# A change to a kernel

A Trainium2 kernel in raw Bass. Each change is traced through the code before it is run; then its result is given, and at the end why.

## The inputs

From the reference program:

~~~python
D_MODEL = 1024
BATCH = 1
SEQ = 512
DEPTH = 1
DEC_BATCH = 1
DEC_SEQ = 2048
PAST_LEN = 128
HEAD_DIM = 64
N_HEADS = 8
N_KV_HEADS = 2
ATTN_W = N_HEADS * HEAD_DIM
KV_W = N_KV_HEADS * HEAD_DIM
CONV_W = D_MODEL - ATTN_W
CONV_GROUPS = 8
CONV_K = 31
WINDOW = 128
BLOCK = 128
D_FF = 2816
FFN_CONV_K = 3
IN_W = ATTN_W + 2 * KV_W + 2 * CONV_W
NEG_INF = -1e30
kernel_name = "hymba_swa_conformer_convffn_encoder"
_drawn_inputs = setup_inputs
def setup_inputs(seed: int = 0) -> dict:
    key = jax.random.key(seed)
    ks = jax.random.split(key, 20)
    f32 = jnp.float32
    nrm = lambda k, shape, s: jax.random.normal(k, shape, dtype=f32) * s
    L = DEPTH
    return {
        "x_prompt": nrm(ks[0], (BATCH, SEQ, D_MODEL), 1.0),
        "x_sample": nrm(ks[1], (DEC_BATCH, DEC_SEQ, D_MODEL), 1.0),
        "norm1_g": 1.0 + nrm(ks[2], (L, D_MODEL), 0.02),
        "w_in": nrm(ks[3], (L, D_MODEL, IN_W), D_MODEL ** -0.5),
        "q_norm_g": 1.0 + nrm(ks[4], (L, HEAD_DIM), 0.02),
        "k_norm_g": 1.0 + nrm(ks[5], (L, HEAD_DIM), 0.02),
        "attn_sink": nrm(ks[6], (L, N_HEADS), 0.5),
        "conv_dw_w": nrm(ks[7], (L, CONV_K, CONV_W), CONV_K ** -0.5),
        "conv_dw_b": nrm(ks[8], (L, CONV_W), 0.02),
        "conv_ln_g": 1.0 + nrm(ks[9], (L, CONV_W), 0.02),
        "conv_ln_b": nrm(ks[10], (L, CONV_W), 0.02),
        "w_out": nrm(ks[11], (L, D_MODEL, D_MODEL), D_MODEL ** -0.5),
        "norm2_g": 1.0 + nrm(ks[12], (L, D_MODEL), 0.02),
        "ffn_w_gate": nrm(ks[13], (L, D_MODEL, D_FF), D_MODEL ** -0.5),
        "ffn_w_up": nrm(ks[14], (L, D_MODEL, D_FF), D_MODEL ** -0.5),
        "ffn_dw_w": nrm(ks[15], (L, FFN_CONV_K, D_FF), FFN_CONV_K ** -0.5),
        "ffn_dw_b": nrm(ks[16], (L, D_FF), 0.02),
        "ffn_w_down": nrm(ks[17], (L, D_FF, D_MODEL), D_FF ** -0.5),
    }
def setup_inputs(seed=0):
    import zlib
    import numpy as np
    out = dict(_drawn_inputs(seed))
    spreads = {}
    factors = {'norm1_g': 5.109,
     'q_norm_g': 8.0,
     'k_norm_g': 8.0,
     'attn_sink': 4.739,
     'conv_dw_b': 11.722,
     'conv_ln_g': 19.151,
     'conv_ln_b': 17.843,
     'norm2_g': 4.075,
     'ffn_dw_b': 5.963}
    for name, (base, spread) in spreads.items():
        noise = np.random.default_rng([zlib.crc32(name.encode()), seed]).standard_normal(out[name].shape)
        drawn = base * np.exp(spread * noise) if base else spread * noise
        out[name] = __import__('jax').numpy.asarray(drawn.astype(out[name].dtype))
    for name, factor in factors.items():
        out[name] = (out[name] * factor).astype(out[name].dtype)
    return out
~~~

## The kernel

This version passes the check below. Parts that the changes do not touch are left out, as marked.

~~~python
from contextlib import ExitStack
import numpy as np
import concourse.bass as bass
from concourse import mybir
F32 = mybir.dt.float32
F32R = mybir.dt.float32r
ALU = mybir.AluOpType
ACT = mybir.ActivationFunctionType
P = 128
D_MODEL = 1024
PROMPT, SAMPLE = 512, 2048
TOKENS = PROMPT + SAMPLE
HEADS, KV_HEADS, HEAD_DIM = 8, 2, 64
GROUP = HEADS // KV_HEADS
ATTN_W = HEADS * HEAD_DIM
KV_W = KV_HEADS * HEAD_DIM
CONV_W = D_MODEL - ATTN_W
# ... lines 18 to 21 left out
FFN_TAPS = 3
KT = D_MODEL // P
CT = CONV_W // P
FT = D_FF // P
# ... lines 26 to 36 left out
PLAIN, PAIRS = 2, 2
TP = 414
WIDTH = (462, 444)
TC = max(WIDTH)
OUT_COLS = sum(WIDTH) + 2 * TP * PAIRS
assert len(WIDTH) == PLAIN and OUT_COLS > TOKENS
PAD_COLS = OUT_COLS + 2
# ... lines 44 to 50 left out
FH = FT // 2
GU_TILES = 2 * FH
D_TILES = KT * FH // KT
RING = 4
AHEAD = 2
# ... lines 56 to 58 left out
def window_start(w):
    return sum(WIDTH[:w]) + TP * max(w - PLAIN, 0)
def needs_chunk(w):
    col = min(window_start(w + 1) + 1, TOKENS + 1)
    return 0 if col <= PROMPT + 1 else min(CHUNKS - 1, 1 + (col - PROMPT - 2) // TB)
A_HEAD = F_GLU
PHASES = [("A", c, 0, PROJ) for c in range(CHUNKS - 1)]
PHASES += [("A", CHUNKS - 1, 0, A_HEAD), ("O", 0), ("A", CHUNKS - 1, A_HEAD, PROJ)]
PHASES += [("G", 0, 0), ("D", 0, 0), ("O", 1), ("G", 0, 1), ("D", 0, 1), ("O", 2)]
PHASES += [("G", 1, 0), ("D", 1, 0), ("O", 3), ("G", 1, 1), ("O", 4), ("D", 1, 1)]
SLOT = []
START = {}
for _p in PHASES:
    START[_p] = len(SLOT)
    if _p[0] == "A":
        SLOT += [("A", _p[1], f) for f in range(_p[2], _p[3])]
    elif _p[0] == "O":
        SLOT += [("O", _p[1], o) for o in range(KT)]
    elif _p[0] == "G":
        SLOT += [("G", _p[1], _p[2], i // 2, i % 2) for i in range(GU_TILES)]
    else:
        SLOT += [("D", _p[1], _p[2], i) for i in range(D_TILES)]
SLOTS = len(SLOT)
AT_SLOT = {s: n for n, s in enumerate(SLOT)}
OUTPUT = {}
for _n, _s in enumerate(SLOT):
    if _s[0] == "D":
        for _o in range(KT):
            if _o * FH // KT == _s[3]:
# ... lines 88 to 90 left out
OUTPUTS = list(OUTPUT)
A_OUTPUTS = OUTPUT["A", CHUNKS - 1, PROJ - 1] + 1
WEIGHT = [s[2] + (PROJ if s[0] == "O" else 0) if s[0] in "AO" else None for s in SLOT]
# ... lines 94 to 99 stand in the diff
NORM1_AT = {0: (5, 6, 7), 1: (5, 5, 7), 2: (5, 5, 8), 3: (4, 5, 6)}
XS_AT = (2, 6, 7, 9)
EXP_AT = (3, 4, 4, 5)
# ... lines 103 to 133 left out
def norm2_slots(c):
    b = START["O", c] + KT
# ... lines 136 to 138 left out
for _c in range(CHUNKS):
    _b = AT_SLOT["A", _c, 0]
# ... lines 141 to 224 left out
    tile = {"A": 0.4, "O": 1.8, "G": 1.6, "D": 0.6}[kind]
# ... lines 226 to 276 left out
WINDOW_STEPS = [(-7, "sum T1"), (-6, "low B11"), (-6, "sum T2"), (-5, "low T1"), (-5, "sum T3"), (-4, "sum T4"),
# ... lines 278 to 287 left out
for _q in range(PAIRS):
# ... lines 289 to 296 left out
                if _s == 0 and _i > 0 and PASS_OF[_i] != PASS_OF[_i - 1] and _p == DOWN_BEHIND[min(PASS_OF[_i - 1], 1)]:
                    PROD += [("D", _q, PASS_OF[_i - 1], _j) for _j in range(down_parts(PASS_OF[_i - 1]))]
    PROD.append(("P", _q, GROUPS - 1, 4))
# ... lines 300 to 306 stand in the diff
ALL_GROUPS = GROUPS * PAIRS
def at(gi, p):
    return AT_PROD["P", gi // GROUPS, gi % GROUPS, p]
# ... lines 310 to 320 left out
for _gi in range(ALL_GROUPS):
    for _e, _p in enumerate((1, 5, 6)):
        ACT_AT[at(_gi, _p) + 1].append(("copy", _gi, _e))
    for _x, _p in enumerate((2, 3, 7)):
        DVE_AT[at(_gi, _p) + 1].append(("add", _gi, _x))
# ... lines 326 to 329 left out
for _gi in range(1, ALL_GROUPS):
    _b = at(_gi - 1, 2) - 2
    for _i, _s in enumerate(SUM_ORDER):
        DVE_AT[_b + _i].append(("sum", _gi, _s))
# ... lines 334 to 407 left out
def encoder_layer(nc, x, x_tok, w_in, w_out, w_ffn, w_down, w_pass, params, consts, y):
    with ExitStack() as ctx:
# ... lines 410 to 416 left out
        x2_d = dram("x2_scratch", (KT, P, PAD_COLS))
# ... lines 418 to 423 left out
        def sem(name):
            return ctx.enter_context(nc.semaphore(name))
# ... lines 426 to 451 left out
        wlo, whi = [t[:, 0] for t in wboth], [t[:, 1] for t in wboth]
# ... lines 453 to 464 left out
        R_Y = R_MID + max(up(4 * FH * 2 * M_PITCH), H + 2 * 4 * TB + H)
# ... lines 466 to 474 left out
        yb, = run(R_Y, ("yb", [P, KT, TC], F32))
# ... lines 476 to 507 left out
        S, qt, win = [s0, s1], [q0, q1], [win0, win1]
# ... lines 509 to 535 left out
        w_offset = dict(zip([("A", 0, a) for a in ("A11", "S1", "A12", "S3")] + [("A22", 0), ("A", 0, "S2"), ("A", 0, "S4")], w_first))
        w_offset.update(zip([("A", 1, a) for a in ("A11", "S1", "S2", "A12", "S4", "S3")] + [("A22", 1), ("A22", 2)] +
# ... lines 538 to 547 left out
        def part_key(gi, a):
            if a == "A22":
                return "A22", gi % 3
            return "A", gi % 2, "S3" if a == "A21" else a
# ... lines 552 to 558 left out
        s_par = sem("params_loaded")
        s_set = sem("constants_set")
        s_zst = sem("pads_stored")
# ... lines 562 to 567 stand in the diff
        s_const = sem("tables_loaded")
        s_x0 = [sem(f"first_x_loaded{p}") for p in range(PIECES)]
        s_x0q = sem("first_x_squared")
# ... lines 571 to 601 left out
        s_l = {k: sem(f"ln_{k}") for k in ("added", "sum", "mean", "centred", "squared", "sq_added", "var", "log",
                                           "scale", "scaled", "swish", "hi", "lo")}
# ... lines 604 to 633 left out
        s_x2st = sem("x2_stored")
# ... lines 635 to 641 left out
        s_c3 = sem("ffn_conv_ready")
        s_sl = sem("ffn_swish_ready")
# ... lines 644 to 650 stand in the diff
        s2_t = sem("pair_window_summed")
        s2_w = [[sem(f"row{r}_parts_loaded{i}") for i in range(2)] for r in range(2)]
# ... lines 653 to 670 left out
        def gu_index(w, h, i):
            return FT * w + FH * h + i
        def d_index(w, h, o):
            return KT * (2 * w + h) + o
        def d_tile(w, h, o):
# ... lines 676 to 694 stand in the diff
                        sp.wait_ge(s_wst[n % RING], 16 * STORED[n - RING])
                if SPLIT[n]:
                    sp.dma_start(wraw[n % RING][:], weight_source(n)).then_inc(s_rw[n % RING], 16)
                else:
                    sp.dma_start(wboth[n % RING][:].bitcast(F32), split_d[WEIGHT[n]]).then_inc(s_rw[n % RING], 16)
# ... lines 700 to 713 left out
            def load_cat(c, half):
                if c == 0:
                    sp.wait_ge(s_used, AT_SLOT["A", CHUNKS - 1, 0])
                else:
                    sp.wait_ge(s_used, START["O", c - 1] + KT)
# ... lines 719 to 726 left out
            def load_residual(c):
                sp.wait_ge(s_used, START["O", c])
# ... lines 729 to 735 left out
            def load_window(w, p):
# ... lines 737 to 743 left out
                else:
                    sp.wait_ge(s_used, START["G", w - 1, 1] + GU_TILES)
                sp.dma_start(hw_raw[:, PK * p:PK * (p + 1), 0:WIDTH[w] + 2],
                             h2_d.rearrange("k p n -> p k n")[:, PK * p:PK * (p + 1), window_start(w):window_start(w + 1) + 2]) \
                  .then_inc(s_hw[p], 16)
            def load_y(w, o):
# ... lines 750 to 756 stand in the diff
                sp.wait_ge(s_h2st, x2_stores(needs_chunk(w)))
                if q == 0:
                    if b in ("B11", "B21"):
                        sp.wait_ge(s_used, START["O", CHUNKS - 1] + KT)
# ... lines 761 to 765 left out
                sp.dma_start(b_raw[b][:], h2_d.rearrange("k p n -> p k n")[:, half:half + KH,
                                                                           window_start(w):window_start(w) + TQ]) \
                  .then_inc(s_hw[B_LOADED.index(b)], 16)
            def load_part(gi, a):
# ... lines 770 to 779 left out
                sp.dma_start(p_raw[part_key(gi, a)][:], w_ffn[2 * f + gi % 2][:, half:half + KH, :]) \
                  .then_inc(s2_w[a in ("A21", "A22")][gi % 2], 16)
            def load_down(d):
# ... lines 783 to 787 left out
                sp.dma_start(p_raw["D", d % DOWN_RING][:], w_pass[d % (len(DOWNS) // PAIRS)]).then_inc(s_rw[d % DOWN_RING], 16)
            def load_pair_y(q, i):
                if q > 0:
                    sp.wait_ge(s_yst[i], 16 * (PLAIN + KT * q))
                else:
                    for o in range(KT):
                        sp.wait_ge(s_yst[o], 16 * PLAIN)
                w = PLAIN + 2 * q + i
                sp.wait_ge(s_x2st, x2_stores(needs_chunk(w)))
                sp.dma_start(yb2[i][:], x2_d.rearrange("k p n -> p k n")[:, :, 1 + window_start(w):1 + window_start(w) + TP]) \
                  .then_inc(s_yl[i], 16)
# ... lines 799 to 801 left out
            def store_last_y(i, o):
                w = PLAIN + 2 * (PAIRS - 1) + i
                sp.wait_ge(s_y, Y_PLAIN + pair_output(PAIRS - 1, i, o) + 1)
                sp.dma_start(y[o, :, window_start(w):window_start(w) + TP], yb2[i][:, o, :]).then_inc(s_ylast, 16)
# ... lines 806 to 832 left out
            for n in range(SLOTS):
# ... lines 834 to 840 left out
                if s[0] == "A" and s[1] + 1 < CHUNKS:
# ... lines 842 to 851 left out
                if n == START["G", 0, 0] - 4:
                    for p in range(PIECES):
                        load_window(0, p)
                if s[0] == "D" and s[2] == 1 and s[1] + 1 < PLAIN and 1 <= s[3] < 1 + PIECES:
                    load_window(s[1] + 1, s[3] - 1)
                if s[0] == "G" and s[2] == 0 and s[4] == 1 and 1 <= s[3] < 1 + KT:
                    load_y(s[1], s[3] - 1)
                for c in range(CHUNKS):
                    if n == START["O", c] - 4:
                        load_cat(c, 1)
                    if n == START["O", c] - (6 if c else 3):
                        load_cat(c, 0)
                    if n + 1 == START["O", c]:
# ... lines 865 to 885 left out
                for i in (1, 0):
                    store_last_y(i, o)
# ... lines 888 to 895 stand in the diff
                dst = k_d if m == 0 else q_d[m - 1]
                pool.dma_start(dst[:, TB * c:TB * (c + 1)], qk[m]).then_inc(s_qst[m], 16)
# ... lines 898 to 947 left out
            def store_x2(c, o):
                pool.wait_ge(s_x2, KT * c + o + 1)
                pool.dma_start(x2_d[o, :, padded(c):padded(c) + TB], x2[c][:, o, :]).then_inc(s_x2st, 16)
# ... lines 951 to 953 left out
            def store_y(w, o):
                pool.wait_ge(s_y, d_index(w, 1, o) + 1)
                pool.dma_start(y[o, :, window_start(w):window_start(w + 1)], yb[:, o, 0:WIDTH[w]]).then_inc(s_yst[o], 16)
# ... lines 957 to 964 stand in the diff
                        store_u(c, (f - F_GLU) // 2)
                if before[0] == "O":
# ... lines 967 to 990 left out
            def store_pair_y(q, i, o):
                n = pair_output(q, i, o)
                w = PLAIN + 2 * q + i
                pool.wait_ge(s_y, Y_PLAIN + n + 1)
                pool.dma_start(y[o, :, window_start(w):window_start(w) + TP], yb2[i][:, o, :]).then_inc(s_yst[i], 16)
# ... lines 996 to 999 left out
            for o in range(KT):
                pool.wait_ge(s_yst[o], 16 * PLAIN)
            for i in range(2):
                pool.wait_ge(s_yst[i], 16 * (PLAIN + KT * (PAIRS - 1)))
# ... lines 1004 to 1014 stand in the diff
                act.wait_ge(s_xt[B % 2], 16 * (B // 2 + 1))
                if b == 0 and c >= 3:
# ... lines 1017 to 1019 left out
            def token_root(c):
# ... lines 1021 to 1023 left out
                nc.scalar.activation(t_rt[c % 2][:], t_ss[c % 2][:], ACT.Sqrt, bias=eps[:, 0:1],
                                     scale=1.0 / D_MODEL).then_inc(s_trt, 1)
            def scale_copy(c):
# ... lines 1027 to 1029 left out
                nc.scalar.activation(rs1[:], bank[SHARE][:], ACT.Copy).then_inc(s_shared, 1)
            def first_squares(p):
                nc.scalar.activation(x0_sq[p][:], x0[:, PK * p:PK * (p + 1), :], ACT.Square).then_inc(s_x0q, 1)
            def first_high(p):
                act.wait_ge(s_x0[p], 16)
                for k in range(PK * p, PK * (p + 1)):
                    hi = nc.scalar.activation(h_hi[0][:, k, :], x0[:, k, :], ACT.Copy, scale=col("g1", k))
                hi.then_inc(s_hhi, 1)
            def first_scale():
                act.wait_ge(s_x0m, 1)
                nc.scalar.activation(rs0[:], bank[A_MISC][:], ACT.Ln, bias=eps[:, 0:1],
                                     scale=1.0 / D_MODEL).then_inc(s_rs1, 1)
                act.wait_ge(s_rs1, 1)
                nc.scalar.activation(rs0[:], rs0[:], ACT.Exp, scale=-0.5).then_inc(s_rs1, 1)
            def h_high(c, p):
                act.wait_ge(s_hf, KT * (c - 1) + PK * (p + 1))
                if c >= 2:
                    act.wait_ge(s_used, AT_SLOT["A", c - 2, PROJ - 1] + 1)
                nc.scalar.activation(h_hi[c % 2][:, PK * p:PK * (p + 1), :], xs[(PIECES * (c - 1) + p) % 2][:], ACT.Copy) \
                  .then_inc(s_hhi, 1)
            def qk_square(c, m):
                act.wait_ge(s_used, AT_SLOT["A", c, m] + 1)
# ... lines 1052 to 1061 left out
                src = bank[out_bank(OUTPUT["A", c, m])]
# ... lines 1063 to 1065 left out
                else:
                    nc.scalar.activation(qk[m], src[:], ACT.Copy).then_inc(s_qc, 1)
                nc.scalar.activation(q_sq[m][:], src[:], ACT.Square).then_inc(s_qs, 1)
            def qk_root(c):
# ... lines 1070 to 1072 left out
                nc.scalar.activation(q_root[:], bank[A_MISC][:], ACT.Sqrt, bias=eps[:, 0:1], scale=1.0 / HEAD_DIM).then_inc(s_qrt, 1)
            def qk_high(c):
                act.wait_ge(s_qri, c + 1)
                nc.scalar.activation(q_hi[:], q_inv[:], ACT.Copy, scale=slope[:, C_SIGN:C_SIGN + 1]).then_inc(s_qis, 1)
            def v_copy(c):
                act.wait_ge(s_used, AT_SLOT["A", c, F_V] + 1)
                if c > 0:
                    act.wait_ge(s_vt, c)
                nc.scalar.activation(v_raw[:], bank[out_bank(OUTPUT["A", c, F_V])][:], ACT.Copy).then_inc(s_vr, 1)
            def v_out(c):
# ... lines 1083 to 1085 left out
                nc.scalar.activation(vb[:], bank[SHARE][:], ACT.Copy).then_inc(s_shared, 1)
            def sigmoid(c, j):
                f = F_GLU + 2 * j
                act.wait_ge(s_used, AT_SLOT["A", c, f] + 1)
# ... lines 1090 to 1096 left out
                nc.scalar.activation(sig[j % 2][:], src[:], ACT.Tanh, scale=0.5).then_inc(s_sig, 1)
            def k_high(c):
                if c == 0:
                    act.wait_ge(s_qn, 1)
                    nc.scalar.activation(kw_hi[:, P:P + TB], qk[0], ACT.Copy).then_inc(s_ahq, 1)
# ... lines 1102 to 1104 left out
                nc.scalar.activation(kw_hi[:, P * n0:P * n1], kw[:, P * n0:P * n1], ACT.Copy).then_inc(s_ahq, 1)
            def attn_q_high(N):
# ... lines 1107 to 1113 left out
                nc.scalar.activation(qt_hi[:], src, ACT.Copy).then_inc(s_ahq, 1)
            def exps(N, t):
# ... lines 1116 to 1119 left out
                for g in range(KV_HEADS):
                    s_ = S[g][:, t, P * ks[0]:P * (ks[-1] + 1)]
                    at = KV_HEADS * t + g
                    nc.scalar.activation(s_, s_, ACT.Exp, bias=nm4[N % 2][:, at:at + 1],
                                         scale=2.0 ** -(GROUP * g + t + 1),
# ... lines 1125 to 1128 left out
            def normalise(N, g):
                act.wait_ge(s_ri, N + 1)
                ks = block_of(N)[2]
                for t in range(GROUP):
                    p_ = S[g][:, t, P * ks[0]:P * (ks[-1] + 1)]
                    at = KV_HEADS * t + g
                    nc.scalar.activation(p_, p_, ACT.Copy, scale=ri4[N % 2][:, at:at + 1]).then_inc(s_p, 1)
# ... lines 1136 to 1141 left out
            def attn_high(N):
# ... lines 1143 to 1145 left out
                nc.scalar.activation(ah[:].bitcast(F32R), bank[SHARE][:].rearrange("p (t q) -> p t q", t=AT),
                                     ACT.Copy).then_inc(s_ahi, 1)
            def ln_mean(c):
                act.wait_ge(s_l["sum"], c + 1)
# ... lines 1150 to 1152 left out
                nc.scalar.activation(ln_st[:], bank[SHARE][:], ACT.Copy, scale=1.0 / CONV_W).then_inc(s_shared, 1)
# ... lines 1154 to 1164 left out
            def ln_scale(c):
                act.wait_ge(s_l["var"], c + 1)
                act.wait_ge(s_l["centred"], c + 1)
                nc.scalar.activation(ln_st[:], bank[SHARE][:], ACT.Ln, bias=eps[:, 1:2],
                                     scale=1.0 / CONV_W).then_inc(s_shared, 1)
                act.wait_ge(s_shared, SHARED["ln_var", c])
                nc.scalar.activation(ln_st[:], ln_st[:], ACT.Exp, scale=-0.5).then_inc(s_l["scale"], 1)
            def ln_swish(c, j):
                act.wait_ge(s_l["scaled"], c + 1)
                nc.scalar.activation(cc[:, j, :], cc[:, j, :], ACT.Silu, bias=col("ln_b", j),
                                     scale=col("ln_g", j)).then_inc(s_l["swish"], 1)
# ... lines 1176 to 1182 left out
                nc.scalar.activation(ln_out[j % 2][0][:].bitcast(F32R), cc[:, j, :], ACT.Copy).then_inc(s_l["hi"], 1)
# ... lines 1184 to 1191 left out
            def norm2_scale(c):
# ... lines 1193 to 1195 left out
                nc.scalar.activation(n2_rs[:], bank[SHARE][:], ACT.Ln, bias=eps[:, 0:1],
                                     scale=1.0 / D_MODEL).then_inc(s_shared, 1)
                act.wait_ge(s_shared, SHARED["norm2", c])
                nc.scalar.activation(n2_rs[:], n2_rs[:], ACT.Exp, scale=-0.5).then_inc(s_n2s, 1)
            def window_high(w, p):
                act.wait_ge(s_hw[p], 16 * (w + 1))
                part = (slice(None), slice(PK * p, PK * (p + 1)), slice(0, WIDTH[w] + 2))
                nc.scalar.activation(hw_hi[part], hw_raw[part], ACT.Copy).then_inc(s_hwhi, 1)
            def gate_copy(w, h, i):
                J = gu_index(w, h, i)
                act.wait_ge(s_used, START["G", w, h] + 2 * i + 1)
# ... lines 1207 to 1215 left out
                nc.scalar.activation(cv[J % 2][:, 0:WIDTH[w]], src[:, 0:WIDTH[w]], ACT.Copy, scale=col("ffn_w", FFN_TAPS * f)).then_inc(s_c1, 1)
                nc.scalar.activation(gb[J % 2][:, 0:WIDTH[w] + 2], src[:, 0:WIDTH[w] + 2], ACT.Copy).then_inc(s_gb, 1)
            def swish(w, h, i):
# ... lines 1219 to 1221 left out
                nc.scalar.activation(t, t, ACT.Silu, bias=col("ffn_b", FH * h + i)).then_inc(s_sl, 1)
            def mid_high(w, h, i):
# ... lines 1224 to 1229 left out
                nc.scalar.activation(mid[:, i, 0, 0:WIDTH[w]], cv[J % 2][:, 0:WIDTH[w]], ACT.Copy).then_inc(s_mhi, 1)
            def part_high(k):
# ... lines 1232 to 1236 left out
                if t[0] == "D":
                    d = DOWN_AT[k]
                    act.wait_ge(s_rw[d % DOWN_RING], 16 * (TILES_IN[d % DOWN_RING] + d // DOWN_RING + 1))
# ... lines 1240 to 1245 left out
                nc.scalar.activation(p_hi[k % HI_RING][:], p_raw[part_of(k)][:], ACT.Copy).then_inc(s_whi, 1)
            def pair_window_high(q, b):
                if q > 0:
                    act.wait_ge(s_used, SLOTS + at(GROUPS * q - 1, {v: p for p, v in B_OF.items()}[b]) + 1)
                if b in B_LOADED:
                    act.wait_ge(s_hw[B_LOADED.index(b)], 16 * (PLAIN + q + 1))
# ... lines 1252 to 1257 left out
                nc.scalar.activation(b_hi[b][:], b_raw[b][:], ACT.Copy).then_inc(s_hwhi, 1)
            def copy_product(gi, e):
# ... lines 1260 to 1266 left out
                nc.scalar.activation(e_buf[e][:, 0:n], src[:, 0:n], ACT.Copy).then_inc(s2_e, 1)
            def pair_tap0(gi, x):
# ... lines 1269 to 1277 left out
                elif x == 3:
                    act.wait_ge(s_yst[KT - 1], 16 * PLAIN)
                nc.scalar.activation(v_buf[x][:], src[:, 0:TP], ACT.Copy,
                                     scale=col("ffn_w", FFN_TAPS * hidden_tile(gi, x))).then_inc(s_c1, 1)
# ... lines 1282 to 1285 left out
            def pair_mid_high(gi, x):
# ... lines 1287 to 1293 left out
                nc.scalar.activation(mid2[:, 2 * (i - PASSES[F][0]) + row, 0, w, :], v_buf[x][:], ACT.Copy).then_inc(s_mhi, 1)
# ... lines 1295 to 1401 left out
        def _(dve):
            def weight_low(n):
                dve.wait_ge(s_whi, SPLITS[n])
                nc.vector.tensor_tensor(wlo[n % RING], wraw[n % RING][:], whi[n % RING].bitcast(F32), ALU.subtract) \
                  .then_inc(s_wlo, 1)
# ... lines 1407 to 1424 left out
            def first_add(p):
# ... lines 1426 to 1428 left out
                nc.vector.tensor_tensor(x0_acc[:], x0_acc[:], x0_sq[p][:], ALU.add).then_inc(s_x0a, 1)
                if p == PIECES - 1:
                    dve.wait_ge(s_x0a, PIECES - 1)
                    nc.vector.tensor_tensor(x0_acc[:, 0, :], x0_acc[:, 0, :], x0_acc[:, 1, :], ALU.add).then_inc(s_x0a, 1)
# ... lines 1433 to 1458 left out
            def qk_low(c):
                dve.wait_ge(s_qis, 2 * c + 1)
                nc.vector.scalar_tensor_tensor(q_parts[:], q_inv[:], slope[:, C_IS_LOW:C_IS_LOW + 1], q_hi[:].bitcast(F32),
                                               ALU.mult, ALU.add).then_inc(s_qis, 1)
# ... lines 1463 to 1468 left out
            def glu(c, j):
                f = F_GLU + 2 * j + 1
                dve.wait_ge(s_used, AT_SLOT["A", c, f] + 1)
# ... lines 1472 to 1478 left out
                if c == 0:
                    nc.vector.scalar_tensor_tensor(ub[j % 2][:], sig[j % 2][:], 1.0, src[:], ALU.add, ALU.mult).then_inc(s_u0, 1)
                    dve.wait_ge(s_u0, j + 1)
                    nc.vector.tensor_tensor(ub[j % 2][:], ub[j % 2][:], rs0[:], ALU.mult).then_inc(s_u, 1)
                else:
                    nc.vector.scalar_tensor_tensor(ub[j % 2][:], sig[j % 2][:], 1.0, src[:], ALU.add, ALU.mult).then_inc(s_u, 1)
            def conv_ops(first, last):
                for m in range(first, last):
# ... lines 1487 to 1498 left out
                    else:
                        dve.wait_ge(s_cv, m - 1)
                        nc.vector.scalar_tensor_tensor(acc, win[i][:, tap:tap + TB], w_tap, acc,
                                                       ALU.mult, ALU.add).then_inc(s_cv, 1)
            def ln_add(c):
# ... lines 1504 to 1506 left out
                nc.vector.tensor_tensor(ln_acc[:], cc[:, 0, :], cc[:, 1, :], ALU.add).then_inc(s_l["added"], 1)
                for j in range(2, CT):
                    dve.wait_ge(s_l["added"], (CT - 1) * c + j - 1)
                    nc.vector.tensor_tensor(ln_acc[:], ln_acc[:], cc[:, j, :], ALU.add).then_inc(s_l["added"], 1)
# ... lines 1511 to 1514 left out
            def ln_add_squares(c, half):
                n = (CT - 1) * c
                dve.wait_ge(s_l["squared"], CT * c + 2 * half + 2)
                if not half:
                    nc.vector.tensor_tensor(ln_acc[:], ln_a[:], ln_b[:], ALU.add).then_inc(s_l["sq_added"], 1)
                else:
                    for i, t in enumerate((ln_a, ln_b)):
                        dve.wait_ge(s_l["sq_added"], n + i + 1)
                        nc.vector.tensor_tensor(ln_acc[:], ln_acc[:], t[:], ALU.add).then_inc(s_l["sq_added"], 1)
            def ln_apply(c):
                dve.wait_ge(s_l["scale"], c + 1)
# ... lines 1526 to 1543 left out
            def add_bias(N, t):
# ... lines 1545 to 1567 left out
                nc.vector.tensor_tensor(es4[i][:, two], sink[:, two], nm4[i][:, two], ALU.add).then_inc(s_es, 1)
            def invert_sums(N):
# ... lines 1570 to 1572 left out
                nc.vector.tensor_tensor(dn4[i][:], rs4[i][:], ee4[i][:], ALU.add).then_inc(s_dnm, 1)
# ... lines 1574 to 1579 left out
            def residual(c, o):
                dve.wait_ge(s_used, START["O", c] + o + 1)
                dve.wait_ge(s_xb[o], 16 * (c + 1))
                nc.vector.tensor_tensor(x2[c][:, o, :], bank[out_bank(OUTPUT["O", c, o])][:], x2[c][:, o, :], ALU.add) \
                  .then_inc(s_x2, 1)
            def norm2_add(c, o):
                n = (KT - 1) * c + o
                dve.wait_ge(s_x2q, KT * c + o + 1)
                if o == 1:
                    if c > 0:
                        dve.wait_ge(s_n2m, c)
                    nc.vector.tensor_tensor(n2_acc[:], sq[0][:], sq[1][:], ALU.add).then_inc(s_n2a, 1)
                else:
                    dve.wait_ge(s_n2a, n - 1)
                    nc.vector.tensor_tensor(n2_acc[:], n2_acc[:], sq[o % 2][:], ALU.add).then_inc(s_n2a, 1)
# ... lines 1595 to 1599 left out
            def window_low(w, p):
                dve.wait_ge(s_hwhi, PIECES * w + p + 1)
                part = (slice(None), slice(PK * p, PK * (p + 1)), slice(0, WIDTH[w] + 2))
                nc.vector.tensor_tensor(hw_lo[part], hw_raw[part], hw_hi[part].bitcast(F32), ALU.subtract).then_inc(s_hwlo, 1)
            def gate_conv(w, h, i):
                J = gu_index(w, h, i)
                f = FH * h + i
                t = cv[J % 2][:, 0:WIDTH[w]]
                dve.wait_ge(s_gb, J + 1)
                dve.wait_ge(s_c1, J + 1)
                nc.vector.scalar_tensor_tensor(t, gb[J % 2][:, 1:WIDTH[w] + 1], col("ffn_w", FFN_TAPS * f + 1), t,
                                               ALU.mult, ALU.add).then_inc(s_c2, 1)
                dve.wait_ge(s_c2, J + 1)
                nc.vector.scalar_tensor_tensor(t, gb[J % 2][:, 2:WIDTH[w] + 2], col("ffn_w", FFN_TAPS * f + 2), t,
                                               ALU.mult, ALU.add).then_inc(s_c3, 1)
            def mid_product(w, h, i):
                J = gu_index(w, h, i)
                dve.wait_ge(s_sl, J + 1)
                dve.wait_ge(s_used, START["G", w, h] + 2 * i + 2)
                t = cv[J % 2][:, 0:WIDTH[w]]
                nc.vector.tensor_tensor(t, bank[out_bank(OUTPUT["G", w, h, i, 1])][:, 0:WIDTH[w]], t, ALU.mult).then_inc(s_m, 1)
            def mid_low(w, h, i):
                J = gu_index(w, h, i)
                dve.wait_ge(s_mhi, J + 1)
                t, hi, lo = cv[J % 2][:, 0:WIDTH[w]], mid[:, i, 0, 0:WIDTH[w]], mid[:, i, 1, 0:WIDTH[w]]
                nc.vector.tensor_tensor(lo, t, hi.bitcast(F32), ALU.subtract) \
                  .then_inc(s_mlo, 1)
            def y_add(w, h, o):
                if o == KT - 1:
                    dve.wait_ge(s_used, START["D", w, h] + D_TILES)
# ... lines 1630 to 1636 stand in the diff
                nc.vector.tensor_tensor(t, bank[out_bank(OUTPUT["D", w, h, o])][:, 0:WIDTH[w]], t, ALU.add).then_inc(s_y, 1)
            def part_sum(gi, a):
# ... lines 1639 to 1651 left out
                nc.vector.tensor_tensor(p_raw[part_key(gi, a)][:], p_raw[part_key(gi, two[0])][:], p_raw[part_key(gi, two[1])][:],
                                        ALU.add if a == "S1" else ALU.subtract).then_inc(s2_s, 1)
            def part_low(k):
                t = PROD[k]
                dve.wait_ge(s_whi, SPLITS[-1] + k + 1)
# ... lines 1657 to 1659 left out
                nc.vector.tensor_tensor(p_lo[part_of(k)][:], p_raw[part_of(k)][:], p_hi[k % HI_RING][:].bitcast(F32),
                                        ALU.subtract).then_inc(s_wlo, 1)
            def pair_window_sum(q, t):
# ... lines 1663 to 1665 left out
                for b in two:
                    if b in B_LOADED:
                        dve.wait_ge(s_hw[B_LOADED.index(b)], 16 * (PLAIN + q + 1))
# ... lines 1669 to 1671 left out
            def pair_window_low(q, b):
                dve.wait_ge(s_hwhi, PIECES * PLAIN + 7 * q + B_ORDER.index(b) + 1)
                dve.wait_ge(s2_t, 4 * q + {"B11": 1, "T1": 2, "T2": 4, "B21": 4, "B22": 3, "T3": 3, "T4": 4}[b])
                nc.vector.tensor_tensor(b_lo[b][:], b_raw[b][:], b_hi[b][:].bitcast(F32), ALU.subtract).then_inc(s_hwlo, 1)
            def pair_add(gi, x):
# ... lines 1677 to 1680 left out
                nc.vector.tensor_tensor(e_buf[e][:, 0:n], output_bank(gi, x)[:, 0:n], e_buf[e][:, 0:n], ALU.add) \
                  .then_inc(s2_add, 1)
            def pair_taps(gi, x):
# ... lines 1684 to 1688 left out
                nc.vector.scalar_tensor_tensor(v[:], src[:, 1:TP + 1], col("ffn_w", FFN_TAPS * f + 1), v[:],
                                               ALU.mult, ALU.add).then_inc(s_c2, 1)
                dve.wait_ge(s_c2, H_PLAIN + n)
                nc.vector.scalar_tensor_tensor(v[:], src[:, 2:TP + 2], col("ffn_w", FFN_TAPS * f + 2), v[:],
                                               ALU.mult, ALU.add).then_inc(s_c3, 1)
# ... lines 1694 to 1711 left out
            def pair_y_add(k):
                q, F = PROD[k][1:3]
                for z, (n, o, i) in enumerate(y_outputs(k)):
                    if z == len(y_outputs(k)) - 1:
                        dve.wait_ge(s_used, SLOTS + k + 1)
# ... lines 1717 to 1723 stand in the diff
                      .then_inc(s_y, 1)
            def side(t):
# ... lines 1726 to 1765 left out
            weight_low(0)
            for p in range(1, PIECES):
                first_low(p)
            weight_low(1)
            for p in range(1, PIECES):
                first_add(p)
            weight_low(2)
            weight_low(3)
# ... lines 1774 to 1780 left out
            for n in range(SLOTS + 1):
                before = SLOT[n - 1] if n > 0 else (None,)
                now = SLOT[n] if n < SLOTS else (None,)
                if before[0] == "A":
# ... lines 1785 to 1789 left out
                elif before[0] == "O":
                    residual(before[1], before[2])
                elif before[0] == "G":
# ... lines 1793 to 1798 left out
                    for o in range(KT):
                        if d_tile(before[1], before[2], o) == n - 1:
                            y_add(before[1], before[2], o)
# ... lines 1802 to 1809 stand in the diff
                    norm2_add(before[1], before[2])
                if now[0] == "D" and now[2] == 1 and now[1] + 1 < PLAIN and 3 <= now[3] < 3 + PIECES:
                    window_low(now[1] + 1, now[3] - 3)
# ... lines 1813 to 1815 left out
                if n == START["G", 0, 0] - 2:
# ... lines 1817 to 1828 left out
            for k in range(PRODS + 4):
                for t in DVE_AT[k]:
                    if t[0] == "add":
# ... lines 1832 to 1840 left out
                    elif t[0] == "sum":
# ... lines 1842 to 1849 left out
        def _(pe):
            def bank_free(e):
# ... lines 1852 to 1856 left out
                if last[0] == "A":
# ... lines 1858 to 1866 left out
                elif last[0] == "O":
                    pe.wait_ge(s_x2, KT * last[1] + last[2] + 1)
                elif last[0] == "G":
                    w, h, i, s = last[1:]
                    if s == 0:
                        pe.wait_ge(s_gb, gu_index(w, h, i) + 1)
                    else:
                        pe.wait_ge(s_m, gu_index(w, h, i) + 1)
# ... lines 1875 to 1884 stand in the diff
                weight_ready(n)
                out = bank[out_bank(e)]
                hi, lo, a, b = h_hi[c % 2], h_lo[c % 2], whi[n % RING], wlo[n % RING]
# ... lines 1888 to 1894 left out
            def first_project():
# ... lines 1896 to 1898 left out
                for i, (x, p) in enumerate(order):
                    if i == 0:
                        pe.wait_ge(s_whi, 1)
                    if x == "lh":
                        pe.wait_ge(s_wlo, 1)
# ... lines 1904 to 1907 left out
                    l, r = wlo[0] if x == "lh" else whi[0], h_lo[0] if x == "hl" else h_hi[0]
# ... lines 1909 to 1912 left out
            def out_project(n, c, o):
                e = OUTPUT["O", c, o]
# ... lines 1915 to 1919 left out
                a, b = whi[n % RING], wlo[n % RING]
# ... lines 1921 to 1925 left out
            def gate_up(n, w, h, i, s):
                e = OUTPUT["G", w, h, i, s]
# ... lines 1928 to 2031 left out
            def ln_sum(c):
                pe.wait_ge(s_shared, SHARED["ln_sum", c] - 1)
                pe.wait_ge(s_l["added"], (CT - 1) * (c + 1))
                nc.tensor.matmul(bank[SHARE][:], ones[:], ln_acc[:], start=True, stop=True).then_inc(s_l["sum"], 1)
# ... lines 2036 to 2040 left out
                pe.wait_ge(s_shared, SHARED["norm2", c] - 1)
                pe.wait_ge(s_n2a, (KT - 1) * (c + 1))
                nc.tensor.matmul(bank[SHARE][:], ones[:], n2_acc[:], start=True, stop=True).then_inc(s_n2m, 1)
# ... lines 2044 to 2050 stand in the diff
                    pe.wait_ge(s_c3 if gate else s_m, H_PLAIN + 4 * hidden_pair(gi - 2) + 4)
                elif p == 5 and gi >= 1:
                    pe.wait_ge(s2_add, 3 * (gi - 1) + seat(gi - 1, 1))
# ... lines 2054 to 2067 left out
                for t in range(KH):
                    for j, (l, r) in enumerate(((a, hi), (a, lo), (b, hi))):
                        mm = nc.tensor.matmul(out, l[:, t, :], r[:, t, cols], start=(p in (1, 2, 5) and t == 0 and j == 0),
# ... lines 2071 to 2077 stand in the diff
                outputs = y_outputs(k)
                def products(n, o, i, rows):
                    for t in rows:
# ... lines 2081 to 2102 left out
            for n in range(SLOTS):
                s = SLOT[n]
                if s[0] == "A":
# ... lines 2106 to 2113 left out
                elif s[0] == "O":
                    out_project(n, s[1], s[2])
                elif s[0] == "G":
# ... lines 2117 to 2140 left out
            pe.wait_ge(s_y, 2 * KT * PLAIN - 3)
            for k in range(PRODS):
                if PROD[k][0] == "P":
                    pair_product(k, *PROD[k][1:])
                else:
                    if k == DOWNS[0]:
                        pe.wait_ge(s_y, 2 * KT * PLAIN)
# ... lines 2148 to 2172 left out
def kernel(**inputs):
# ... lines 2174 to 2177 left out
    w_in = i["w_in"][0]
# ... lines 2179 to 2182 left out
    w_out = i["w_out"][0]
    attn_rows = w_out[:ATTN_W].reshape(KV_HEADS, GROUP, HEAD_DIM, D_MODEL).transpose(1, 0, 2, 3)
    w_out_t = weight_tiles(np.concatenate([attn_rows.reshape(ATTN_W, D_MODEL), w_out[ATTN_W:]], 0))
    w_ffn = np.stack([weight_tiles(i["ffn_w_gate"][0]), weight_tiles(i["ffn_w_up"][0])], 1)
    w_ffn = w_ffn.reshape(2 * FT, P, KT, P)
    down = weight_tiles(i["ffn_w_down"][0]).reshape(KT, P, 2, FH, P)
    w_down = down.transpose(2, 0, 3, 1, 4).reshape(2, D_TILES, KT, P, P).transpose(0, 1, 3, 2, 4)
# ... lines 2190 to 2218 left out
~~~

## The check

Each version is built for the chip and then run in the instruction-level simulator with its race detector on. The run must end, and the outputs must be finite and agree with the reference within bounds. A version can fail by a data race, a semaphore race, a deadlock, NaN or inf, wrong values, a read of memory that it has not written, or a refusal by the build. The simulator fills memory that was never written with NaN and refuses most reads of bytes that still belong to an earlier tile.

## Change 1, to the kernel above

~~~diff
--- before.py
+++ after.py
@@ -94,6 +94,9 @@
 STORES = [s[0] in "AO" and WEIGHT.index(WEIGHT[n]) == n for n, s in enumerate(SLOT)]
 SPLIT = [s[0] not in "AO" or STORES[n] for n, s in enumerate(SLOT)]
 SPLITS = [sum(SPLIT[:n + 1]) for n in range(SLOTS)]
+DMA_SPLIT = [SPLIT[n] and n >= RING for n in range(SLOTS)]
+LOADED = [sum(not x for x in DMA_SPLIT[n % RING:n + 1:RING]) for n in range(SLOTS)]
+ADDED = [sum(DMA_SPLIT[n % RING:n + 1:RING]) for n in range(SLOTS)]
 STORED = [sum(STORES[n % RING:n + 1:RING]) for n in range(SLOTS)]
 ATTN_AT = {0: (16, 9), 1: (56, 11), 2: (99, 9), 3: (136, 11), 4: (178, 9)}
 CONV_AT = {0: (12, 45), 1: (56, 84), 2: (93, 125), 3: (139, 169), 4: (183, 212)}
@@ -300,7 +303,7 @@
     PROD += [("D", _q, len(PASSES) - 1, _j) for _j in range(down_parts(len(PASSES) - 1))]
 PRODS = len(PROD)
 Y_PLAIN, H_PLAIN, DN_PLAIN = 2 * KT * PLAIN, FT * PLAIN, 2 * (KT - 1) * PLAIN
-TILES_IN = [len(range(i, SLOTS, RING)) for i in range(RING)]
+TILES_IN = [sum(not x for x in DMA_SPLIT[i::RING]) for i in range(RING)]
 AT_PROD = {p: k for k, p in enumerate(PROD)}
 DOWNS = [k for k, p in enumerate(PROD) if p[0] == "D"]
 DOWN_AT = {k: d for d, k in enumerate(DOWNS)}
@@ -562,6 +565,7 @@
         s_rw = [sem(f"weight_loaded{i}") for i in range(RING)]
         s_whi = sem("weight_hi_ready")
         s_wlo = sem("weight_lo_ready")
+        s_wadd = [sem(f"weight_hi_loaded_then_lo_added{i}") for i in range(RING)]
         s_wst = [sem(f"weight_stored{i}") for i in range(RING)]
         s_used = sem("weight_used")
         s_dn = sem("down_output_ready")
@@ -644,7 +648,7 @@
         s_m = sem("mid_ready")
         s_mhi = sem("mid_hi_ready")
         s_mlo = sem("mid_lo_ready")
-        s_yl = [sem(f"y_residual_loaded{i}") for i in range(KT)]
+        s_yl = [sem(f"y_residual_loaded{i}") for i in range(KT // 2)]
         s_y = sem("y_ready")
         s_yst = [sem(f"y_stored{i}") for i in range(KT)]
         s_ylast = sem("last_y_stored")
@@ -676,19 +680,22 @@
             return START["D", w, h] + (o * FH + FH - 1) // KT
         def x2_stores(c):
             return 16 * KT * (c + 1)
+        def weight_source(n):
+            s = SLOT[n]
+            if s[0] == "A":
+                return w_in[s[2]]
+            if s[0] == "O":
+                return w_out[s[2]]
+            if s[0] == "G":
+                return w_ffn[2 * (FH * s[2] + s[3]) + s[4]]
+            return w_down[s[2], s[3]]
         X_FROM = (R_X - R_MID) // (2 * 4 * M_PITCH)
         @block.sync
         def _(sp):
-            def weight_source(n):
-                s = SLOT[n]
-                if s[0] == "A":
-                    return w_in[s[2]]
-                if s[0] == "O":
-                    return w_out[s[2]]
-                if s[0] == "G":
-                    return w_ffn[2 * (FH * s[2] + s[3]) + s[4]]
-                return w_down[s[2], s[3]]
             def load_weight(n):
+                if DMA_SPLIT[n]:
+                    sp.wait_ge(s_used, n - RING + 1)
+                    return
                 if n >= RING:
                     sp.wait_ge(s_used, n - RING + 1)
                     if STORES[n - RING]:
@@ -750,7 +757,7 @@
                 if w > 0:
                     sp.wait_ge(s_yst[o], 16 * w)
                 sp.wait_ge(s_x2st, x2_stores(needs_chunk(w)))
-                sp.dma_start(yb[:, o, 0:WIDTH[w]], x2_d[o, :, 1 + window_start(w):1 + window_start(w + 1)]).then_inc(s_yl[o], 16)
+                sp.dma_start(yb[:, o, 0:WIDTH[w]], x2_d[o, :, 1 + window_start(w):1 + window_start(w + 1)]).then_inc(s_yl[o // 2], 16)
             def load_pair_window(q, b):
                 w = PLAIN + 2 * q + (b in ("B12", "B22"))
                 half = KH * (b in ("B21", "B22"))
@@ -888,8 +895,19 @@
             sp.wait_ge(s_ylast, 16 * 2 * KT)
         @block.gpsimd
         def _(pool):
+            def load_weight_high(n):
+                pool.wait_ge(s_used, n - RING + 1)
+                if STORES[n - RING]:
+                    pool.wait_ge(s_wst[n % RING], 16 * STORED[n - RING])
+                pool.dma_start(whi[n % RING], weight_source(n)).then_inc(s_wadd[n % RING], 16)
+            def add_weight_low(n):
+                pool.wait_ge(s_whi, SPLITS[n])
+                pool.dma_start(wlo[n % RING], weight_source(n), accum_op=ALU.add).then_inc(s_wadd[n % RING], 16)
             def store_weight(n):
-                pool.wait_ge(s_wlo, SPLITS[n])
+                if DMA_SPLIT[n]:
+                    pool.wait_ge(s_wadd[n % RING], 32 * ADDED[n])
+                else:
+                    pool.wait_ge(s_wlo, SPLITS[n])
                 pool.dma_start(split_d[WEIGHT[n]], wboth[n % RING][:].bitcast(F32)).then_inc(s_wst[n % RING], 16)
             def store_qk(c, m):
                 pool.wait_ge(s_qn, NORMED * c + m + 1)
@@ -957,8 +975,12 @@
             store_weight(0)
             for n in range(SLOTS + 1):
                 before = SLOT[n - 1] if n > 0 else (None,)
+                if n + AHEAD < SLOTS and DMA_SPLIT[n + AHEAD]:
+                    add_weight_low(n + AHEAD)
                 if n + 1 < SLOTS and STORES[n + 1]:
                     store_weight(n + 1)
+                if n + RING - 1 < SLOTS and DMA_SPLIT[n + RING - 1]:
+                    load_weight_high(n + RING - 1)
                 if before[0] == "A":
                     c, f = before[1], before[2]
                     if f > F_GLU and (f - F_GLU) % 2 == 1:
@@ -1004,11 +1026,17 @@
         @block.scalar
         def _(act):
             def weight_high(n):
-                act.wait_ge(s_rw[n % RING], 16 * (n // RING + 1))
+                if DMA_SPLIT[n]:
+                    act.wait_ge(s_wadd[n % RING], 32 * ADDED[n] - 16)
+                else:
+                    act.wait_ge(s_rw[n % RING], 16 * LOADED[n])
                 if n >= RING:
                     act.wait_ge(s_used, n - RING + 1)
                     if STORES[n - RING]:
                         act.wait_ge(s_wst[n % RING], 16 * STORED[n - RING])
+                if DMA_SPLIT[n]:
+                    nc.scalar.activation(wlo[n % RING], whi[n % RING].bitcast(F32), ACT.Copy, scale=-1.0).then_inc(s_whi, 1)
+                    return
                 nc.scalar.activation(whi[n % RING], wraw[n % RING][:], ACT.Copy).then_inc(s_whi, 1)
             def token_squares(c, b):
                 B = BLOCKS * (c - 1) + b
@@ -1630,7 +1658,7 @@
                 else:
                     dve.wait_ge(s_dn, (KT - 1) * (2 * w + h) + o + 1)
                 if h == 0:
-                    dve.wait_ge(s_yl[o], 16 * (w + 1))
+                    dve.wait_ge(s_yl[o // 2], 32 * (w + 1))
                 else:
                     dve.wait_ge(s_y, d_index(w, 0, o) + 1)
                 t = yb[:, o, 0:WIDTH[w]]
@@ -1717,7 +1745,7 @@
                     else:
                         dve.wait_ge(s_dn, DN_PLAIN + n + 1 - DOWN_AT[k])
                     if F == 0:
-                        dve.wait_ge(s_yl[i], 16 * (PLAIN + q + 1))
+                        dve.wait_ge(s_yl[i], 16 * (2 * PLAIN + q + 1))
                     else:
                         dve.wait_ge(s_y, Y_PLAIN + n - 2 * KT + 1)
                     nc.vector.tensor_tensor(yb2[i][:, o, :], bank[BANK_Y[n % 4]][:, 0:TP], yb2[i][:, o, :], ALU.add) \
@@ -1802,8 +1830,6 @@
                 for t in DVE_SIDE[n]:
                     if t[0] in DVE_EARLY:
                         side(t)
-                if RING <= n + AHEAD < SLOTS and SPLIT[n + AHEAD]:
-                    weight_low(n + AHEAD)
                 if before[0] == "G" and before[4] == 1:
                     mid_low(*before[1:4])
                 if before[0] == "O" and before[2] >= 1:
@@ -1875,10 +1901,12 @@
                 else:
                     pe.wait_ge(s_y, d_index(*last[1:]) + 1)
             def weight_ready(n):
-                if SPLIT[n]:
+                if DMA_SPLIT[n]:
+                    pe.wait_ge(s_wadd[n % RING], 32 * ADDED[n])
+                elif SPLIT[n]:
                     pe.wait_ge(s_wlo, SPLITS[n])
                 else:
-                    pe.wait_ge(s_rw[n % RING], 16 * (n // RING + 1))
+                    pe.wait_ge(s_rw[n % RING], 16 * LOADED[n])
             def project(n, c, f):
                 e = OUTPUT["A", c, f]
                 bank_free(e)
@@ -2044,7 +2072,7 @@
             def pair_product(k, q, g, p):
                 gi = GROUPS * q + g
                 gate = gi % 2 == 0
-                pe.wait_ge(s_wlo, SPLITS[-1] + k + 1)
+                pe.wait_ge(s_wlo, RING + k + 1)
                 if g == 0:
                     pe.wait_ge(s_hwlo, PIECES * PLAIN + 7 * q + B_ORDER.index(B_OF[p]) + 1)
                 if p == 1 and gi >= 2:
@@ -2071,7 +2099,7 @@
                                               stop=(t == KH - 1 and j == 2), skip_group_check=(p in (3, 4, 6, 7)))
                 mm.then_inc(s_used, 1)
             def pair_down(k, q, F, j):
-                pe.wait_ge(s_wlo, SPLITS[-1] + k + 1)
+                pe.wait_ge(s_wlo, RING + k + 1)
                 deep = 2 * len(PASSES[F])
                 u = ROW_PAIRS * q + PASSES[F][-1]
                 a, b = p_hi[k % HI_RING], p_lo[part_of(k)]
~~~

### Trace

1. The hunks in order.
 - Constants: `DMA_SPLIT`, `LOADED` and `ADDED` are added.
 - `TILES_IN` counts only tiles outside `DMA_SPLIT`.
 - Four semaphores `s_wadd[0..3]` are added.
 - `s_yl` shrinks from `KT` = 8 to 4.
 - `weight_source` moves out of `sp`. `load_weight` returns early for DMA_SPLIT slots.
 - `load_y` increments `s_yl[o // 2]`.
 - `pool` gains `load_weight_high` and `add_weight_low`, `store_weight` gets a second wait, and the pool loop calls both new helpers.
 - ACT `weight_high` writes `wlo = -whi` for these slots.
 - `y_add` and the pair y add take new `s_yl` counts.
 - DVE's in-loop `weight_low` is removed.
 - PE's `weight_ready`, `pair_product` and `pair_down` take new counts.

2. The arithmetic constants. Slots 0..3 are A tiles of chunk 0, first occurrences, so `SPLIT` is true and `DMA_SPLIT` false. `LOADED` there is 1 and `weight_high(0..3)` waits 16, as before. Slot 4 has `ADDED[4]` = 1 and slot 8 has 2, if both are split. A reused A tile of chunk 1 raises only `LOADED`. The slots' increments to `s_rw` now come from SP loads of non-DMA_SPLIT slots only, which is what `LOADED` counts. `TILES_IN[i]` is the same sum to the end, and `part_high` adds `d // DOWN_RING + 1` to it. These agree.

3. Is `whi` rounded when a DMA fills it? ACT previously produced the float32r value. `whi[n % RING]` is bitcast to F32 for reading and is the split tile's native view, and the passing loads bitcast `wboth` to F32 to avoid a cast. `pool.dma_start(whi[n % RING], weight_source(n))` has no bitcast, so a float32r destination takes float32 data. The Trainium skill's DMA page says a float32r destination always casts, and that casts belong to GpSimd-issued DMAs. The issuing queue is `pool`, so it is legal there.

4. The low part: ACT writes `wlo = -1.0 * whi`, exact in float32r. Then `pool.dma_start(wlo[...], weight_source(n), accum_op=ALU.add)` gives w - hi. Accumulate is also a GpSimd-only feature on that page, so the queue is right. Whether the add happens before the source is narrowed decides if lo is w - hi or zero. The Trainium skill does not say how cast and accumulate combine in one DMA. This stays a residual value or build risk. Shapes: each partition of `wlo` holds 8 x 128 elements, and the source tile has the same `[P, KT, P]` form.

5. Accumulate hazard: the same page warns that another write in between is lost. Who else writes `wlo[r]`? ACT's negation, awaited by `pool.wait_ge(s_whi, SPLITS[n])`. `s_whi` rises once per split on ACT in order, so the count names exactly slot n. The next writer is slot n+4, behind `s_used >= n+1`, and PE waited `32 * ADDED[n]` before using slot n. Closed.

6. Is `whi` overwritten while still read? `load_weight_high(4)` waits `s_used >= 1`, and since `STORES[0]`, `s_wst[0] >= 16`. PE's slot 0 waited for `s_wlo`, so DVE's `weight_low(0)` has read `whi`. For n = 8, ACT's read of `whi` for slot 4 precedes `s_whi`, hence the add, hence PE, hence `s_used`. A non-split load by SP after a DMA_SPLIT slot also waits `s_used` and the store. For ACT's write of `wlo`, `weight_high` still waits both `s_used` and `s_wst`. Ordered.

7. Could `s_wadd` be met by the wrong increments? On ring 0, slot 4: the load brings 16, ACT waits 32*1-16 = 16, the add brings 32, PE waits 32. The add is issued only after ACT passed its wait, and the load of slot 8 only after PE passed its own. Never are two DMAs in flight on one of these semaphores, so the skill's warning about shared counts does not bite.

8. Pool queue order, by hand. Iteration 1: `store_weight(2)`, then `load_weight_high(4)`, waiting slot 0's finish. Iteration 2: `add_weight_low(4)`, waiting ACT's negation; `store_weight(3)`; `load_weight_high(5)`. Iteration 3: add 5, store 4 (needs 32 on ring 0, issued one iteration earlier), load 6. In general, at iteration n the load for n+2 went out at n-1, its add goes out now, and the store for n+1 follows an add from n-1. `load_weight_high(n+3)` needs the store of n-1, issued at n-2. No self-wait. At the end, `n + AHEAD < SLOTS` and `n + RING - 1 < SLOTS` stop both.

9. Does the pool now stall PE in a cycle? Before the stores of iteration n run, weights up to slot n+2 are on their way, so PE can finish slots n..n+2 while pool waits in those stores. The printed ones, `store_u`, `store_x2` and `store_y`, wait for DVE results of slot n-1; `residual` and `y_add` run at DVE iteration n, which no longer touches weights. ACT's negation of n+2 needs only pool iteration n-1. The remaining pool stores (lines 967 to 990) and ACT's call site are left out; a store needing slot n+3 would deadlock, but nothing printed shows one.

10. The removed DVE block: its `s_wlo` increments for n >= 4 vanish. `s_wlo` reaches 4 from `weight_low(0..3)`, then one per `part_low`. The pair waits `RING + k + 1` = 5 at k = 0. `store_weight(0..3)` waits at most 4, and `first_project` waits 1. `part_low` waits `s_whi` at `SPLITS[-1] + k + 1`, and ACT still increments `s_whi` once per split on both branches. Any left-out wait on `s_wlo` with the old base would hang; none is printed.

11. Folded `s_yl`. Window 0: loads o = 0 and o = 1 both raise `s_yl[0]`, and `y_add` waits 32, so both have landed. Could window 1's load of o = 0 fill the count early? It waits `s_yst[0] >= 16`, the store after `y_add(0,1,0)`, which follows DVE's waits for 32. No. Window 1 waits 64. After that `s_yl[0]` is 64 = 16*2*PLAIN; pair q = 0 waits 16*5 = 80 and q = 1 waits 96 on indices 0 and 1. `load_pair_y` first waits all plain stores. Index 7 // 2 = 3 is in range. Four semaphores were added and four removed, so the total is unchanged.

12. SP pacing: the early return still waits `s_used >= n - 3`, so later SP work is no earlier than before. `wraw` is unused after slot 3, so nothing in the main loop reads stale staging bytes; no new SBUF tile appears.

13. Weighing. Every printed ordering closes. The riskiest new access is the accumulating DMA onto `wlo`, closed for order by `pool.wait_ge(s_whi, SPLITS[n])` and PE's `32 * ADDED[n]`. Its numeric side, cast together with accumulate, is open, followed by a hang through unseen pool stores. The forecast is a pass.

Verdict before the run: it passes the check (chance of passing: 70 in 100).

### Result

The version passed the check. It also gave the right result on a Trainium2 chip.

## Why change 1 passed

A near version failed with a data race:

~~~text
RaceCondition: Single-core race (core 0)
WRITE(yb_62) without proper synchronization with prior op READ(h_hi0_75) which is PE instruction #2133, but this WRITE is only synchronized with PE instructions through #2130. The current op is SDMA packets on HWDGE queue of SP (qSPDynamicHW) engines 0,1,2,3,4,5,6,7,8,9,10,11,12,13,14,15 (#128 on engine 0).
Prior Instruction I-16838 :  PE Matmult out=[dt.float32@bank2_set:[[512, 128], [1, 512]]] in=[dt.float32r@h_hi0_75_set:[[4096, 128], [1, 512]], dt.float32r@weights2_51_set:[[2048, 128], [1, 128]]] start_tensor_calc=False stop_tensor_calc=False tile_size=(128, 128) tile_position=(0, 0) 
[cut]
~~~

From that version to this one:

~~~diff
--- before.py
+++ after.py
@@ -695,4 +695,5 @@
             def load_weight(n):
                 if DMA_SPLIT[n]:
+                    sp.wait_ge(s_used, n - RING + 1)
                     return
                 if n >= RING:
~~~

The place most easily broken is SP's pacing. For a `DMA_SPLIT` slot, `load_weight` no longer loads anything, but SP is an in-order queue and its later loads rely on the waits it has already passed.

`load_y` for window 0 waits only for `s_x2st` at `x2_stores(0)`; `needs_chunk(0)` is 0, since column 463 is at most 513. Those stores follow the `("O", 0)` products, so the wait covers the last chunk's projections before `A_HEAD`; it orders nothing against those from `A_HEAD` on, which `PHASES` puts after `("O", 0)` and directly before `("G", 0, 0)`.

The near version returned with no wait. Its message names the pair: the SP DMA writing `yb_62` against PE's read of `h_hi0_75`, instruction #2133, with the write synchronized only through #2130. The two names evidently share SBUF bytes; the layout lines are left out. The reader is likely a projection of the last chunk.

The kept `sp.wait_ge(s_used, n - RING + 1)` closes this. The first `load_y` comes at slot `START["G", 0, 0] + 3`; if `load_weight` has reached that slot (call site left out), `s_used` is at least `START["G", 0, 0]`, so every A slot is finished. The original kernel had the same wait under `if n >= RING:`.

The deciding rule, from the code and the message: a wait on the issuing queue also orders that queue's later DMAs. On the chip this version gave the right result; no chip run of the near version is shown.

The trace in hindsight. The forecast was right. Step 12 decided it: the early return keeps `s_used >= n - 3`. It did not name what depends on that wait, `yb` over `h_hi0`, and step 13 ranked another access as the riskiest.

One clause is false. Step 12: "so later SP work is no earlier than before". The old `load_weight` also waited for `s_wst` where `STORES[n - RING]`, for instance at slots 4 to 7; the early return drops that wait, so SP may run earlier there.

The other counts recompute: 5 at k = 0, 32 and 64, then 80 and 96.

The result settles step 4's value and build risk, as far as the check's bounds and the chip run reach, and step 9's and step 10's fear of a hang in left-out lines.

To carry over. When a load moves off a queue, check which later DMAs on that queue relied on the wait that went with it, especially those writing a buffer that shares SBUF bytes with an operand PE still reads.
